# Clean-up pass over the hand-synchronised trunk kernel: Chain helper state, scratch scope handling, engine program declarations and line wrapping

A Trainium2 kernel in raw Bass, reviewed for correctness before it was run.

## The reference

~~~python
import jax
import jax.numpy as jnp
from jax import lax
import numpy as np
D_MODEL = 2048
BATCH = 1
SEQ = 256
DEPTH = 2
N_EVEN = (DEPTH + 1) // 2
N_ODD = DEPTH // 2
FOX_HEADS = 8
FOX_HEAD_DIM = 128
FOX_WIDTH = FOX_HEADS * FOX_HEAD_DIM
Q_BLOCK = 128
RWKV_HEAD_DIM = 64
RWKV_WIDTH = D_MODEL - FOX_WIDTH
RWKV_HEADS = RWKV_WIDTH // RWKV_HEAD_DIM
DECAY_RANK = 96
ICLR_RANK = 96
GATE_RANK = 256
GN_EPS = 64e-5
FOX_COLS = 3 * FOX_WIDTH + FOX_HEADS
RWKV_COLS = 3 * RWKV_WIDTH + DECAY_RANK + ICLR_RANK + GATE_RANK
IN_COLS = FOX_COLS + RWKV_COLS
POOL_WINDOWS = (2, 4, 8, 16)
POOL_GROUPS = len(POOL_WINDOWS)
POOL_GROUP_DIM = D_MODEL // POOL_GROUPS
D_FF = 5632
CONV_WIDTH = 3
RMS_EPS = 1e-6
kernel_name = 'fox_rwkv7_pool_hybrid'
def rmsnorm(x, g):
    xf = x.astype(jnp.float32)
    y = xf * lax.rsqrt(jnp.mean(xf * xf, axis=-1, keepdims=True) + RMS_EPS)
    return (y * g.astype(jnp.float32)).astype(x.dtype)
def token_shift(x):
    return jnp.pad(x, ((0, 0), (1, 0), (0, 0)))[:, :-1]
def forgetting_attention(q, k, v, log_f):
    B, S, H, Dh = q.shape
    nb = S // Q_BLOCK
    c = jnp.cumsum(log_f, axis=1)
    c_keys = c.transpose(0, 2, 1)
    q_blocks = q.reshape(B, nb, Q_BLOCK, H, Dh).transpose(1, 0, 3, 2, 4)
    c_blocks = c.reshape(B, nb, Q_BLOCK, H).transpose(1, 0, 3, 2)
    k_pos = jnp.arange(S)
    scale = Dh ** -0.5
    def one_block(args):
        i, q_i, c_i = args
        s = jnp.einsum('bhqd,bkhd->bhqk', q_i, k, preferred_element_type=jnp.float32) * scale
        s = s + (c_i[..., :, None] - c_keys[..., None, :])
        q_pos = i * Q_BLOCK + jnp.arange(Q_BLOCK)
        causal = k_pos[None, :] <= q_pos[:, None]
        s = jnp.where(causal, s, -jnp.inf)
        p = jax.nn.softmax(s, axis=-1)
        return jnp.einsum('bhqk,bkhd->bqhd', p.astype(v.dtype), v)
    out = lax.map(one_block, (jnp.arange(nb), q_blocks, c_blocks))
    return out.transpose(1, 0, 2, 3, 4).reshape(B, S, H * Dh)
def rwkv7_scan(r, log_w, k, v, a, kk):
    B, S, H, N = r.shape
    def step(state, inp):
        r_t, lw_t, k_t, v_t, a_t, kk_t = inp
        s_kk = jnp.einsum('bhvk,bhk->bhv', state, kk_t)
        state = (state * jnp.exp(lw_t)[:, :, None, :]
                 - s_kk[..., None] * (kk_t * a_t)[:, :, None, :]
                 + v_t[..., None] * k_t[:, :, None, :])
        y_t = jnp.einsum('bhvk,bhk->bhv', state, r_t)
        return state, y_t
    xs = tuple(t.transpose(1, 0, 2, 3) for t in (r, log_w, k, v, a, kk))
    state0 = jnp.zeros((B, H, N, N), jnp.float32)
    _, y = lax.scan(step, state0, xs)
    return y.transpose(1, 0, 2, 3)
def fox_rwkv_layer(x, norm_g, w_in, b_f, shift_mu, w0, w_decay_up, a0, w_iclr_up,
                   w_gate_up, k_k, k_a, r_k, gn_w, gn_b, w_out):
    B, S, _ = x.shape
    f32 = jnp.float32
    h = rmsnorm(x, norm_g)
    p = h @ w_in
    fa = p[..., :FOX_COLS]
    rw = p[..., FOX_COLS:].astype(f32)
    q, k, v, f_logit = jnp.split(fa, [FOX_WIDTH, 2 * FOX_WIDTH, 3 * FOX_WIDTH], axis=-1)
    log_f = jax.nn.log_sigmoid(f_logit.astype(f32) + b_f.astype(f32))
    hs = (B, S, FOX_HEADS, FOX_HEAD_DIM)
    o_a = forgetting_attention(q.reshape(hs), k.reshape(hs), v.reshape(hs), log_f)
    rw = rw + (token_shift(rw) - rw) * shift_mu.astype(f32)
    r, kb, vb, wd, ad, gd = jnp.split(
        rw, [RWKV_WIDTH, 2 * RWKV_WIDTH, 3 * RWKV_WIDTH,
             3 * RWKV_WIDTH + DECAY_RANK, 3 * RWKV_WIDTH + DECAY_RANK + ICLR_RANK], axis=-1)
    log_w = -jnp.exp(-jax.nn.softplus(-(w0.astype(f32) + jnp.tanh(wd) @ w_decay_up.astype(f32))) - 0.5)
    a = jax.nn.sigmoid(a0.astype(f32) + ad @ w_iclr_up.astype(f32))
    g = jax.nn.sigmoid(gd) @ w_gate_up.astype(f32)
    hr = (B, S, RWKV_HEADS, RWKV_HEAD_DIM)
    kk = (kb * k_k.astype(f32)).reshape(hr)
    kk = kk / jnp.maximum(jnp.sqrt(jnp.sum(kk * kk, axis=-1, keepdims=True)), 1e-12)
    kb = kb * (1.0 + (a - 1.0) * k_a.astype(f32))
    r_h, k_h, v_h = r.reshape(hr), kb.reshape(hr), vb.reshape(hr)
    y = rwkv7_scan(r_h, log_w.reshape(hr), k_h, v_h, a.reshape(hr), kk)
    mu = jnp.mean(y, axis=-1, keepdims=True)
    var = jnp.mean(jnp.square(y - mu), axis=-1, keepdims=True)
    y = ((y - mu) * lax.rsqrt(var + GN_EPS) * gn_w.astype(f32).reshape(RWKV_HEADS, RWKV_HEAD_DIM)
         + gn_b.astype(f32).reshape(RWKV_HEADS, RWKV_HEAD_DIM))
    y = y + jnp.sum(r_h * k_h * r_k.astype(f32), axis=-1, keepdims=True) * v_h
    o_b = (y.reshape(B, S, RWKV_WIDTH) * g).astype(x.dtype)
    mixed = jnp.concatenate([o_a.astype(x.dtype), o_b], axis=-1)
    return x + mixed @ w_out
def pool_layer(x, norm_g, w_pool, pool_scale):
    B, S, D = x.shape
    h = rmsnorm(x, norm_g).astype(jnp.float32).reshape(B, S, POOL_GROUPS, POOL_GROUP_DIM)
    cs = jnp.pad(jnp.cumsum(h, axis=1), ((0, 0), (1, 0), (0, 0), (0, 0)))
    t = jnp.arange(S)
    win = jnp.array(POOL_WINDOWS, dtype=jnp.int32)
    lo = jnp.maximum(t[:, None] + 1 - win[None, :], 0)
    grp = jnp.arange(POOL_GROUPS)[None, :]
    window_sum = cs[:, 1:] - cs[:, lo, grp]
    count = jnp.minimum(t[:, None] + 1, win[None, :]).astype(jnp.float32)
    pooled = window_sum / count[None, :, :, None] - h
    y = jnp.einsum('bsgc,gcd->bsgd', pooled.astype(x.dtype), w_pool).reshape(B, S, D)
    return x + y * pool_scale
def conv_ffn(x, norm_g, w_up, conv_w, conv_b, w_down):
    h = rmsnorm(x, norm_g)
    u = h @ w_up
    C = u.shape[-1]
    u = lax.conv_general_dilated(
        u, conv_w[:, None, :].astype(u.dtype), window_strides=(1,),
        padding=[(CONV_WIDTH - 1, 0)], dimension_numbers=('NWC', 'WIO', 'NWC'),
        feature_group_count=C) + conv_b
    gate, val = jnp.split(u, 2, axis=-1)
    return x + (jax.nn.silu(gate) * val) @ w_down
def setup_inputs(seed: int = 0) -> dict:
    key = jax.random.key(seed)
    ks = iter(jax.random.split(key, 32))
    f32 = jnp.float32
    def nrm(shape, scale):
        return jax.random.normal(next(ks), shape, f32) * scale
    def uni(shape, lo, hi):
        return jax.random.uniform(next(ks), shape, f32, lo, hi)
    E, O, L, D = N_EVEN, N_ODD, DEPTH, D_MODEL
    return {
        'x': nrm((BATCH, SEQ, D), 1.0),
        'mix_norm': 1.0 + nrm((E, D), 0.02),
        'w_in': nrm((E, D, IN_COLS), D ** -0.5),
        'b_f': uni((E, FOX_HEADS), 1.0, 6.0),
        'shift_mu': uni((E, RWKV_COLS), 0.0, 1.0),
        'w0': uni((E, RWKV_WIDTH), -6.0, -1.0),
        'w_decay_up': nrm((E, DECAY_RANK, RWKV_WIDTH), 0.1 * DECAY_RANK ** -0.5),
        'a0': nrm((E, RWKV_WIDTH), 0.1),
        'w_iclr_up': nrm((E, ICLR_RANK, RWKV_WIDTH), ICLR_RANK ** -0.5),
        'w_gate_up': nrm((E, GATE_RANK, RWKV_WIDTH), GATE_RANK ** -0.5),
        'k_k': 0.85 + nrm((E, RWKV_WIDTH), 0.02),
        'k_a': 1.0 + nrm((E, RWKV_WIDTH), 0.02),
        'r_k': nrm((E, RWKV_HEADS, RWKV_HEAD_DIM), 0.1),
        'gn_w': 1.0 + nrm((E, RWKV_WIDTH), 0.02),
        'gn_b': nrm((E, RWKV_WIDTH), 0.02),
        'w_out': nrm((E, D, D), D ** -0.5),
        'pool_norm': 1.0 + nrm((O, D), 0.02),
        'w_pool': nrm((O, POOL_GROUPS, POOL_GROUP_DIM, POOL_GROUP_DIM), POOL_GROUP_DIM ** -0.5),
        'pool_scale': uni((O, D), 0.5, 1.0),
        'ffn_norm': 1.0 + nrm((L, D), 0.02),
        'w_ffn_up': nrm((L, D, 2 * D_FF), D ** -0.5),
        'conv_w': nrm((L, CONV_WIDTH, 2 * D_FF), CONV_WIDTH ** -0.5),
        'conv_b': nrm((L, 2 * D_FF), 0.02),
        'w_ffn_down': nrm((L, D_FF, D), D_FF ** -0.5),
        'final_norm': 1.0 + nrm((D,), 0.02),
    }
def reference(x, mix_norm, w_in, b_f, shift_mu, w0, w_decay_up, a0, w_iclr_up, w_gate_up,
              k_k, k_a, r_k, gn_w, gn_b, w_out, pool_norm, w_pool, pool_scale,
              ffn_norm, w_ffn_up, conv_w, conv_b, w_ffn_down, final_norm):
    e = 0
    o = 0
    for layer in range(DEPTH):
        if layer % 2 == 0:
            x = fox_rwkv_layer(x, mix_norm[e], w_in[e], b_f[e], shift_mu[e], w0[e],
                               w_decay_up[e], a0[e], w_iclr_up[e], w_gate_up[e],
                               k_k[e], k_a[e], r_k[e], gn_w[e], gn_b[e], w_out[e])
            e += 1
        else:
            x = pool_layer(x, pool_norm[o], w_pool[o], pool_scale[o])
            o += 1
        x = conv_ffn(x, ffn_norm[layer], w_ffn_up[layer], conv_w[layer], conv_b[layer],
                     w_ffn_down[layer])
    return rmsnorm(x, final_norm)
_drawn_inputs = setup_inputs
def setup_inputs(seed=0):
    import zlib
    import numpy as np
    out = dict(_drawn_inputs(seed))
    spreads = {}
    factors = {'mix_norm': 3.088,
     'w_decay_up': 37.473,
     'a0': 3.545,
     'k_k': 64.0,
     'k_a': 6.352,
     'gn_w': 51.752,
     'gn_b': 59.472,
     'pool_norm': 46.256,
     'ffn_norm': 11.438,
     'conv_b': 11.661,
     'final_norm': 8.057}
    for name, (base, spread) in spreads.items():
        noise = np.random.default_rng([zlib.crc32(name.encode()), seed]).standard_normal(out[name].shape)
        drawn = base * np.exp(spread * noise) if base else spread * noise
        out[name] = jnp.asarray(drawn.astype(out[name].dtype))
    for name, factor in factors.items():
        out[name] = (out[name] * factor).astype(out[name].dtype)
    return out
~~~

## The kernel before

This version passed the check below.

Parts that the change does not touch are left out, as marked.

~~~python
from contextlib import ExitStack, contextmanager
import concourse.bass as bass
from concourse import mybir
F32 = mybir.dt.float32
F32R = mybir.dt.float32r
U8 = mybir.dt.uint8
ALU = mybir.AluOpType
ACT = mybir.ActivationFunctionType
AX = mybir.AxisListType
P = 128
T = 256
D = 2048
DC = D // P
HEADS = 8
PAIRS = 8
LORA = 96
D_FF = 5632
QUARTERS = 4
FC = D_FF // P // QUARTERS
RMS_EPS = 1e-6
GN_EPS = 64e-5
EXP_HALF = 0.6065306597126334
ATT_SCALE = P ** -0.5
SLOTS = 4
UA = 8 * P
UB = FC * P
LEVELS = 6
MU_R, MU_K, MU_V, W0, A0, K_K, K_A, R_K, GN_W, GN_B = range(10)
ONE_LOW, ONE_UP, IDENT, HEAD_BLOCKS, CAUSAL, MASKS = 6, 7, 8, 9, 10, 11
TILES = 6
G_LOW, G_IN, G_OUT = 2, PAIRS * TILES // 2, DC // 2
MIX_ORDER = (*range(PAIRS - 1), *range(PAIRS, PAIRS + HEADS), PAIRS - 1)
G_UP, G_DOWN, G_POOL = FC, DC // SLOTS, 2
G_QUARTER = G_UP + G_DOWN
FIRST_IN = G_LOW
FIRST_OUT = FIRST_IN + G_IN
FIRST_FFN0 = FIRST_OUT + G_OUT
FIRST_POOL = FIRST_FFN0 + QUARTERS * G_QUARTER
FIRST_FFN1 = FIRST_POOL + G_POOL
FIRST_FFN = (FIRST_FFN0, FIRST_FFN1)
R_QUARTER = 2 * G_UP + 4 * G_DOWN
R_OUT = 2 * FIRST_OUT
R_FFN0 = R_OUT + 2 * DC
R_POOL = R_FFN0 + QUARTERS * R_QUARTER
R_FFN = (R_FFN0, R_POOL + DC)
SECOND_OUT = FIRST_OUT + G_OUT // 2
class Chain:
    def __init__(self, eng, sem):
        self.eng, self.sem, self.base, self.k = eng, sem, 0, 0
    def link(self, ins):
        self.k += 1
        ins.then_inc(self.sem, 1)
        self.eng.wait_ge(self.sem, self.base + self.k)
    def mark(self, ins):
        self.k += 1
        ins.then_inc(self.sem, 1)
        return self.base + self.k
    def done(self, count):
        self.eng.wait_ge(self.sem, count)
    @contextmanager
    def loop(self, count, per, start=0):
        base = self.base + self.k
        with self.eng.Fori(start, count) as i:
            self.base, self.k = per * i + (base - per * start), 0
            yield i
            assert self.k == per, (self.k, per)
        self.base, self.k = base + per * (count - start), 0
def chunk(t, c, lo=0, hi=T):
    return t[:, bass.ds(c, 1), lo:hi].rearrange("p o t -> p (o t)")
def half_blocks(t, lv, odd):
    return t.rearrange("p (n two b) -> p n two b", two=2, b=2 ** (lv + 1))[:, :, odd]
def trunk(nc, x_in, gains, wa, wb, mix_p, mu0, b_f, lora, conv_p, pool_p, mats, inv_count, out):
    with ExitStack() as ctx:
        def sb(name, shape, dt=F32):
            return ctx.enter_context(nc.sbuf_tensor(name, shape, dt))
        def sem(name):
            return ctx.enter_context(nc.semaphore(name))
        x = sb("x", [P, DC, T])
        scope = ExitStack()
        def shared(name, shape, dt=F32):
            return scope.enter_context(nc.sbuf_tensor(name, shape, dt))
        pooled = shared("pooled", [P, DC, 16 + T])
        scope.close()
        h = sb("h", [P, DC, 2 * T], F32R)
        w_raw = sb("w_raw", [P, SLOTS, UB])
# ... lines 86 to 94 left out
        mat = sb("mat", [P, 14, P])
        ones = sb("ones", [P, P])
        sq = sb("sq", [P, T])
        ssum = sb("ssum", [P, T])
# ... lines 99 to 101 left out
        e_pad = sb("e_pad", [P, 2, 2 + T])
        forget = sb("forget", [P, 2, T])
        mixed = sb("mixed", [P, PAIRS + HEADS, T])
        prob = w_raw[:, 0, UA:UA + 3 * P]
        prob_t = w_raw[:, 1, UA:UA + 3 * P]
# ... lines 107 to 113 left out
        forget_sel = shared("forget_sel", [P, T])
        rkv = shared("rkv", [P, 3, T])
        gate = shared("gate", [P, T])
        iclr = shared("iclr", [P, T])
        log_w = shared("log_w", [P, T])
        kk = shared("kk", [P, T])
        kn = shared("kn", [P, T])
        rs = shared("rs", [P, T])
        cum = shared("cum", [P, 2, P + 1])
        neg_mid = shared("neg_mid", [P, 2])
        dec = shared("dec", [P, 2, P + 1])
        inv_dec = shared("inv_dec", [P, 2, P + 1])
        kr = shared("kr", [P, 2, 2 * P])
        kinv = shared("kinv", [P, 2, P])
        binv = shared("binv", [P, 2, P])
        tok = shared("tok", [P, 4, P])
        akr = shared("akr", [P, 4, 2 * P])
        abr = shared("abr", [P, 4, 2 * P])
        al = shared("al", [P, 4, P])
        inv = shared("inv", [P, 2, 4, P])
        off = shared("off", [P, 4, P])
        w1 = shared("w1", [P, 4, P])
        ru = shared("ru", [P, 2, P])
        state = shared("state", [P, P])
        state_scale = shared("state_scale", [P, 1])
        y = shared("y", [P, T])
        y_sq = shared("y_sq", [P, T])
        var = shared("var", [P, T])
        scope.close()
        h_next = sb("h_next", [P, DC, 2 * T], F32R)
        scope.close()
        u_t = sb("u_t", [P, 4, T])
        invc = sb("invc", [P, 4, T])
        win = sb("win", [P, 4, 16 + T])
        win_b = sb("win_b", [P, 2, 16 + T])
        sq_by = sb("sq_by", [P, 2, T])
        aux = ctx.enter_context(nc.psum_tensor("aux", [P, 6, 512], F32))
        acc = [ctx.enter_context(nc.psum_tensor(f"acc{b}", [P, 512], F32)) for b in range(2)] + [aux[:, 0], aux[:, 1]]
        params_landed = sem("params_landed")
        gain_landed = sem("gain_landed")
        x_landed = [sem(f"x_landed{q}") for q in range(4)]
        w_landed = [sem(f"w_landed{s}") for s in range(SLOTS)]
        names = {}
        def S(name):
            if name not in names:
                names[name] = sem(name)
            return names[name]
        hi_ready, lo_ready, units_done = S("hi_ready"), S("lo_ready"), S("units_done")
        acc_free = S("acc_free")
        x_done = S("x_chunks_final")
        def mat_b(k, n):
            return mat[:, k:k + 1, :].to_broadcast([P, n, P])
        block = ctx.enter_context(nc.Block())
        @block.sync
        def _(sp):
            sp.dma_start(gain[:], gains).then_inc(gain_landed, 16)
            for s in range(SLOTS):
                quarter = slice(4 * s, 4 * s + 4)
                sp.dma_start(x[:, quarter], x_in[:, quarter]).then_inc(x_landed[s], 16)
                sp.dma_start(w_raw[:, s, 0:UA], wa[s]).then_inc(w_landed[s], 16)
            for dst, src in ((mixp, mix_p), (mu_low, mu0), (bf, b_f), (mat, mats), (convp, conv_p),
                             (poolp, pool_p)):
                sp.dma_start(dst[:], src).then_inc(params_landed, 16)
            def load(w, first, g, n, cols):
                with sp.Fori(0, n) as i:
                    for s in range(SLOTS):
                        sp.wait_ge(lo_ready, 4 * i + (4 * g + s - 3))
                        src = w[bass.ds(4 * i + (4 * first + s), 1)].rearrange("o p c -> (o p) c")
                        sp.dma_start(w_raw[:, s, 0:cols], src).then_inc(w_landed[s], 16)
            load(wa, 1, 1, FIRST_FFN0 - 1, UA)
            sp.wait_ge(S("mixed_ready"), PAIRS + HEADS)
            sp.dma_start(invc[:], inv_count).then_inc(S("counts_landed"), 16)
            g, a, b = FIRST_FFN0, FIRST_FFN0, 0
            for layer in range(2):
                for q in range(QUARTERS):
                    load(wa, a, g, G_UP, UA)
                    load(wb, b, g + G_UP, G_DOWN, UB)
                    g, a, b = g + G_QUARTER, a + G_UP, b + G_DOWN
                if layer == 0:
                    load(wa, a, g, G_POOL, UA)
                    g, a = g + G_POOL, a + G_POOL
            for c in range(0, DC, 4):
                sp.wait_ge(S("out_ready"), c + 4)
                sp.dma_start(out[:, c:c + 4], x[:, c:c + 4]).then_inc(S("out_stored"), 16)
            sp.wait_ge(S("out_stored"), 16 * DC // 4)
        @block.gpsimd
        def _(pool):
            consts = S("consts_ready")
            for t, v in ((ones, 1.0), (e_pad, 0.0), (cum, 0.0), (akr, 0.0),
                         (abr, 0.0), (al, 0.0), (forget_sel, 0.0)):
                nc.gpsimd.memset(t[:], v).then_inc(consts, 1)
            pool.wait_ge(consts, N_CONSTS)
            def norm(n, k):
                if k:
                    pool.wait_ge(S("square_sum_ps"), n)
                nc.gpsimd.memset(ssum[:], 0.0).then_inc(S("sum_cleared"), 1)
                pool.wait_ge(S("sum_cleared"), k + 1)
                with pool.Fori(0, DC) as c:
                    pool.wait_ge(x_done, c + (DC * (n - 1) + 1))
                    nc.gpsimd.tensor_tensor(sq[:], chunk(x, c), chunk(x, c), ALU.mult).then_inc(S("squared"), 1)
                    pool.wait_ge(S("squared"), c + (DC * k + 1))
                    nc.gpsimd.tensor_tensor(ssum[:], ssum[:], sq[:], ALU.add).then_inc(S("summed"), 1)
                    pool.wait_ge(S("summed"), c + (DC * k + 1))
            for c in range(DC):
                if c % 4 == 0:
                    pool.wait_ge(x_landed[c // 4], 16)
                if c > 1:
                    pool.wait_ge(S("square_added"), c - 1)
                nc.gpsimd.tensor_tensor(sq_by[:, c % 2], x[:, c], x[:, c], ALU.mult).then_inc(S("squares_ready"), 1)
            with pool.Fori(0, PAIRS) as j:
                pool.wait_ge(S("al_masked"), 2 * j + 2)
                for lv in range(LEVELS):
                    if lv:
                        pool.wait_ge(S("w1_ps"), LEVELS * j + lv)
                    nc.gpsimd.tensor_tensor(off[:], al[:], mat_b(lv, 4), ALU.mult).then_inc(S("off_ready"), 1)
            norm(1, 0)
            norm(2, 1)
            own = Chain(pool, S("pool_own"))
            own.link(nc.gpsimd.memset(win_b[:, :, 0:16], 0.0))
            pool.wait_ge(S("pads_ready"), 1)
            pool.wait_ge(S("counts_landed"), 16)
            for c in range(DC // 2, DC):
                pool.wait_ge(acc_free, R_POOL + c - DC // 2 + 3)
                windows(nc.gpsimd, own, [c], win_b, pooled, invc)
                pool.sem_inc(S("pooled_ready"), 1)
            norm(4, 2)
        @block.scalar
        def _(act):
            def hi(g, s, cols):
# ... lines 243 to 277 left out
            act.wait_ge(S("forget_abs"), 1)
            fg = forget[LORA:LORA + HEADS, 1]
            nc.scalar.activation(fg, fg, ACT.Exp, scale=-1.0).then_inc(S("forget_exp"), 1)
            act.wait_ge(S("forget_exp"), 1)
            nc.scalar.activation(fg, fg, ACT.Ln, bias=ones[LORA:LORA + HEADS, 0:1]).then_inc(S("forget_ln"), 1)
            def unit_hi(i, u):
                hi(TILES // 2 * i + (FIRST_IN + u // SLOTS), u % SLOTS, UA)
# ... lines 285 to 318 left out
            def body(i, mix, load):
# ... lines 320 to 324 left out
                if out_too:
                    act.wait_ge(units_done, 4 * FIRST_OUT)
                    act.wait_ge(S("rwkv_done"), PAIRS - 1)
                    act.wait_ge(S("attn_done"), HEADS - 1)
                    mixed_hi(*range(14))
                    out_hi(0, 1, 2)
# ... lines 331 to 362 left out
                if mix:
                    copy_w1(j, 4)
                    if out_too:
                        act.wait_ge(S("attn_done"), HEADS)
                        mixed_hi(14)
                        out_hi(8)
# ... lines 369 to 429 left out
            act.wait_ge(S("rwkv_done"), PAIRS)
            act.wait_ge(S("attn_done"), HEADS)
            act.wait_ge(S("lora_landed"), 16 * (PAIRS + 1))
            act.wait_ge(S("gate_landed"), 16 * (PAIRS + 1))
# ... lines 434 to 439 left out
            def feature_hi(pair, c):
                act.wait_ge(S("product_ready"), pair + 1)
                nc.scalar.activation(chunk(h, c), u_t[:, 3], ACT.Identity).then_inc(S("feature_hi_ready"), 1)
            def tap(n, conv, e):
                act.wait_ge(acc_free, n + e + 3)
                par = lambda k: convp[:, bass.ds(conv + e, 1), k]
                nc.scalar.activation(u_t[:, e], e_pad[:, e, 2:], ACT.Identity, scale=par(2), bias=par(3)) \
                    .then_inc(S("tap_ready"), 1)
            def up_pair(g, n, pair, c, conv, cols, first=False, last=False):
                hi(g, 0, cols)
                if not first:
                    feature_hi(pair - 1, c - 1)
                hi(g, 1, cols)
                tap(n, conv, 0)
                hi(g, 2, cols)
                act.wait_ge(S("gate_ready"), pair + 1)
                nc.scalar.activation(u_t[:, 2], u_t[:, 0], ACT.Tanh, scale=0.5).then_inc(S("tanh_ready"), 1)
                if not last:
                    hi(g, 3, cols)
                tap(n, conv, 1)
                if last:
                    hi(g, 3, cols)
# ... lines 462 to 492 left out
            root(4)
        @block.vector
        def _(dve):
            own = Chain(dve, S("dve_own"))
            tt, ts, stt = nc.vector.tensor_tensor, nc.vector.tensor_scalar, nc.vector.scalar_tensor_tensor
            dve.sem_inc(acc_free, 2)
            def lo(g, s, cols):
                dve.wait_ge(hi_ready, 4 * g + (s + 5))
                tt(w_lo[:, s, 0:cols], w_raw[:, s, 0:cols], w_hi[:, s, 0:cols].bitcast(F32), ALU.subtract) \
                    .then_inc(lo_ready, 1)
            def read_result(bank, n, done, read):
                dve.wait_ge(units_done, done)
                read(acc[bank][:, 0:T]).then_inc(acc_free, 1)
                dve.wait_ge(acc_free, n + 3)
            def times_rstd(dst):
                return lambda result: tt(dst, result, rstd[:], ALU.mult)
            def scaled_result(b, bank, n):
                read_result(bank, n, 2 * n + 2, times_rstd(e_pad[:, b, 2:]))
            def shifted(dst, b, mu, rows=P):
                e, before = e_pad[0:rows, b, 2:], e_pad[0:rows, b, 1:1 + T]
                own.link(tt(tmp[0:rows], before, e, ALU.subtract))
                return stt(out=dst, in0=tmp[0:rows], scalar=mu, in1=e, op0=ALU.mult, op1=ALU.add)
            def split(dst, c, src):
                own.link(nc.vector.tensor_copy(chunk(dst, c), src))
                return tt(chunk(dst, c, T, 2 * T), src, chunk(dst, c).bitcast(F32), ALU.subtract)
            def next_h(which, c, n, h=h_next):
# ... lines 519 to 521 left out
            def mean_square(n):
                dve.wait_ge(S("square_sum_ps"), n + 1)
                ts(ms[:], aux[:, 4, 0:T], 1.0 / D, RMS_EPS, ALU.mult, ALU.add).then_inc(S("mean_square_ready"), 1)
                dve.wait_ge(S("rms_ready"), n + 1)
                nc.vector.reciprocal(rstd[:], ms[:]).then_inc(S("rstd_ready"), 1)
                dve.wait_ge(S("rstd_ready"), n + 1)
            dve.wait_ge(gain_landed, 16)
# ... lines 529 to 533 left out
            dve.wait_ge(params_landed, 16 * N_PARAMS)
            dve.wait_ge(S("consts_ready"), N_CONSTS)
            for c in range(2):
                own.link(nc.vector.tensor_copy(mask[:, c].rearrange("p (a b) -> p a b", a=3), mat[:, MASKS:MASKS + 3]))
            ts(mixp[:, :, W0:A0 + 1], mixp[:, :, W0:A0 + 1], 0.5, None, ALU.mult).then_inc(S("halved"), 1)
            mean_square(0)
            for g in range(G_LOW):
                for e in range(2):
                    n = 2 * g + e
                    lo(g, 2 * e, UA)
                    scaled_result(e, n % 2, n)
                    lo(g, 2 * e + 1, UA)
                    if n == 0:
                        rows = slice(LORA, LORA + HEADS)
                        fx, fm = forget[rows, 0], forget[rows, 1]
                        own.link(ts(fx, e_pad[rows, 0, 2:], bf[rows, 0:1], None, ALU.add))
                        stt(out=fm, in0=fx, scalar=-1.0, in1=fx, op0=ALU.mult, op1=ALU.max) \
                            .then_inc(S("forget_abs"), 1)
                    rows = LORA if n < 2 else P
                    ins = shifted(low[0:rows, n], e, mu_low[0:rows, n:n + 1], rows)
                    if n < 3:
                        own.link(ins)
                    else:
                        ins.then_inc(S("low_shifted"), 1)
            dve.wait_ge(S("low_tanh"), 2)
            ts(low[:, 2:4], low[:, 2:4], 0.5, 0.5, ALU.mult, ALU.add).then_inc(S("low_ready"), 1)
            dve.wait_ge(S("forget_ln"), 1)
            rows = slice(LORA, LORA + HEADS)
            own.link(stt(out=forget[rows, 0], in0=forget[rows, 0], scalar=0.0, in1=forget[rows, 1], op0=ALU.min,
                         op1=ALU.subtract))
            own.link(nc.vector.tensor_tensor_scan(forget[rows, 1], ones[rows, 0:1].to_broadcast([HEADS, T]), forget[rows, 0], 0.0, ALU.mult,
                                                  ALU.add))
            ts(forget[rows, 0], forget[rows, 1], -1.0 / ATT_SCALE, None, ALU.mult).then_inc(S("forget_ready"), 1)
            def unit_lo(i, u):
                lo(TILES // 2 * i + (FIRST_IN + u // SLOTS), u % SLOTS, UA)
            def rwkv_result(i, t):
                scaled_result(t % 2, t % 2, TILES * i + (2 * FIRST_IN + t))
                own.link(shifted(rkv[:, t], t % 2, mixp[:, bass.ds(i, 1), MU_R + t]))
            def fox_result(i, t):
                n = TILES * i + (2 * FIRST_IN + t)
                read_result(t % 2, n, 2 * n + 2, times_rstd(qkv[:, t - 3]))
            r, k, v = rkv[:, 0], rkv[:, 1], rkv[:, 2]
            halves = lambda t: t.rearrange("p (a b) -> p a b", a=2)
            def key_square(i):
                own.link(ts(kk[:], k, mixp[:, bass.ds(i, 1), K_K], None, ALU.mult))
                tt(kn[:], kk[:], kk[:], ALU.mult).then_inc(S("key_squared"), 1)
            def key_norm(i):
                dve.wait_ge(S("key_norm_ps"), i + 1)
                ts(rs[:], aux[:, 5, 0:T], 1e-24, None, ALU.max).then_inc(S("key_norm_ready"), 1)
            def low_rank(i):
                dve.wait_ge(S("lora_read"), i + 1)
                own.link(ts(log_w[:], log_w[:], -EXP_HALF / 2, -EXP_HALF / 2, ALU.mult, ALU.add))
                a = own.mark(ts(iclr[:], iclr[:], 0.5, 0.5, ALU.mult, ALU.add))
                for c in range(2):
                    scan = own.mark(nc.vector.tensor_tensor_scan(cum[:, c, 1:], ones[:], log_w[:, c * P:c * P + P],
                                                                 0.0, ALU.mult, ALU.add))
                own.done(scan)
                ts(neg_mid[:], cum[:, :, P // 2], -1.0, None, ALU.mult).then_inc(S("cum_ready"), 1)
            def bonus_product(i):
                own.link(ts(y[:], iclr[:], 1.0, mixp[:, bass.ds(i, 1), K_A], ALU.subtract, ALU.mult))
                own.link(stt(out=k, in0=y[:], scalar=1.0, in1=k, op0=ALU.add, op1=ALU.mult))
                stt(out=y_sq[:], in0=r, scalar=mixp[:, bass.ds(i, 1), R_K], in1=k, op0=ALU.mult, op1=ALU.mult) \
                    .then_inc(S("bonus_product"), 1)
# ... lines 597 to 599 left out
            def keys(i):
                dve.wait_ge(S("key_root_ready"), i + 1)
                own.link(nc.vector.reciprocal(rs[:], rs[:]))
                own.link(tt(kk[:], kk[:], rs[:], ALU.mult))
                own.link(stt(out=kn[:], in0=kk[:], scalar=-1.0, in1=iclr[:], op0=ALU.mult, op1=ALU.mult))
                dve.wait_ge(S("decay_ready"), i + 1)
                tt(kinv[:], halves(k), inv_dec[:, :, 1:], ALU.mult)
# ... lines 607 to 610 left out
            def masked_grams(j):
                dve.wait_ge(S("grams_ps"), 2 * j + 2)
                tt(state_scale[:], dec[:, 0, P:P + 1], inv_dec[:, 1, 0:1], ALU.mult)
                for hd in range(2):
                    nc.vector.copy_predicated(al[:, 2 * hd:2 * hd + 2], mask[:, :, 2 * P:],
                                              aux[:, 4 + hd, 0:2 * P].rearrange("p (a b) -> p a b", a=2)) \
                        .then_inc(S("al_masked"), 1)
                for hd in range(2):
                    nc.vector.copy_predicated(abr[:, 2 * hd:2 * hd + 2], mask[:, :, 0:2 * P],
                                              aux[:, 2 + hd].rearrange("p (a b) -> p a b", a=2)) \
                        .then_inc(S("abr_masked"), 1)
                dve.wait_ge(S("al_masked"), 2 * j + 2)
                low_blocks = own.mark(tt(inv[:, 1], al[:], mat_b(ONE_LOW, 4), ALU.mult))
                dve.wait_ge(S("abr_masked"), 2 * j + 2)
                up_blocks = own.mark(tt(inv[:, 0], abr[:, :, 0:P], mat_b(ONE_UP, 4), ALU.mult))
                own.done(low_blocks)
                tt(inv[:, 1], inv[:, 1], mat_b(IDENT, 4), ALU.add).then_inc(S("inv_ready"), 1)
                own.done(up_blocks)
                tt(inv[:, 0], inv[:, 0], mat_b(IDENT, 4), ALU.add).then_inc(S("inv_t_ready"), 1)
                for hd in range(2):
                    nc.vector.copy_predicated(akr[:, 2 * hd:2 * hd + 2], mask[:, :, 0:2 * P],
                                              aux[:, hd].rearrange("p (a b) -> p a b", a=2)) \
                        .then_inc(S("akr_masked"), 1)
            def doubled(j, lv):
                def add(m, bank):
                    rows, n = slice(0, 64 if lv == LEVELS - 1 else P), P >> (lv + 2)
                    blocks = half_blocks(inv[rows, m].rearrange("p a b -> p (a b)"), lv, 1 - m)
                    product = aux[rows, bank, 0:2 * P].rearrange("p (n b) -> p n b", n=4 * n)
                    return tt(blocks, blocks, product, ALU.add)
                dve.wait_ge(S("inv_t_ps"), LEVELS * j + (lv + 1))
                dve.wait_ge(S("inv_t_ready"), (LEVELS + 1) * j + (lv + 1))
                add(0, 2).then_inc(S("inv_t_ready"), 1)
                if lv < LEVELS - 1:
                    dve.wait_ge(S("inv_ps"), (LEVELS - 1) * j + (lv + 1))
                    dve.wait_ge(S("inv_ready"), LEVELS * j + (lv + 1))
                    add(1, 3).then_inc(S("inv_ready"), 1)
            def next_state(j):
                dve.wait_ge(S("state_ps"), j + 1)
                stt(out=state[:], in0=aux[:, 2, 0:P], scalar=state_scale[:], in1=mat[:, HEAD_BLOCKS], op0=ALU.mult,
                    op1=ALU.mult).then_inc(S("state_ready"), 1)
            def centred(j):
                dve.wait_ge(S("mean_ps"), j + 1)
                stt(out=y[:], in0=aux[:, 2, 0:T], scalar=-1.0 / 64, in1=y[:], op0=ALU.mult, op1=ALU.add) \
                    .then_inc(S("y_centred"), 1)
            def variance(j):
                dve.wait_ge(S("var_ps"), j + 1)
                ts(var[:], aux[:, 0, 0:T], 1.0 / 64, GN_EPS, ALU.mult, ALU.add).then_inc(S("var_ready"), 1)
            def normed(j):
                dve.wait_ge(S("group_root_ready"), j + 1)
                own.link(nc.vector.reciprocal(var[:], var[:]))
                tt(y[:], y[:], var[:], ALU.mult).then_inc(S("y_scaled"), 1)
            def gated(j):
                dve.wait_ge(S("group_norm_ready"), j + 1)
                own.link(tt(y[:], y[:], chunk(mixed, j), ALU.add))
                dve.wait_ge(S("gate_read"), j + 1)
                tt(chunk(mixed, j), y[:], gate[:], ALU.mult).then_inc(S("rwkv_done"), 1)
            def scores(n):
                dve.wait_ge(S("scores_ps"), n + 1)
                first = own.mark(tt(prob[:, 0:P], aux[:, 1, 0:P], mat[:, CAUSAL], ALU.add))
                own.mark(nc.vector.tensor_copy(prob[:, P:2 * P], aux[:, 1, P:2 * P]))
                second = own.mark(tt(prob[:, 2 * P:], aux[:, 1, 2 * P:3 * P], mat[:, CAUSAL], ALU.add))
                own.done(first)
                own.mark(nc.vector.tensor_reduce(row_max[:, 0:1], prob[:, 0:P], AX.X, ALU.max))
                own.done(second)
                own.link(nc.vector.tensor_reduce(row_max[:, 1:2], prob[:, P:], AX.X, ALU.max))
                ts(row_max, row_max, -ATT_SCALE, None, ALU.mult).then_inc(S("scores_ready"), 1)
            def probabilities(n):
                dve.wait_ge(S("exp_ready"), n + 1)
                own.link(nc.vector.reciprocal(row_sum, row_sum))
                ts(prob[:, 0:P], prob[:, 0:P], row_sum[:, 0:1], None, ALU.mult)
                ts(prob[:, P:], prob[:, P:], row_sum[:, 1:2], None, ALU.mult).then_inc(S("probs_ready"), 1)
            def attended(n):
                dve.wait_ge(S("attn_ps"), n + 1)
                nc.vector.tensor_copy(chunk(mixed, n + PAIRS), aux[:, 1, 0:T]).then_inc(S("attn_done"), 1)
            def add_to_x(c, bank, n, done, final, apart=False):
                dve.wait_ge(units_done, done)
                if apart:
                    own.link(tt(chunk(x, c), chunk(x, c), acc[bank][:, T:2 * T], ALU.add))
                ins = tt(chunk(x, c), chunk(x, c), acc[bank][:, 0:T], ALU.add)
                if final is None:
                    ins.then_inc(acc_free, 1)
# ... lines 692 to 704 left out
            def body(i, mix, load):
# ... lines 706 to 785 left out
                if load:
                    fox_result(i, 5)
                    rows = slice(LORA, LORA + HEADS)
                    ts(forget_sel[rows], forget[rows, 0], mat[rows, IDENT, bass.ds(i + LORA, 1)], None, ALU.mult) \
                        .then_inc(S("qkv_ready"), 1)
                if mix:
# ... lines 792 to 808 left out
            mean_square(1)
            def taps(conv, e, k):
                return stt(out=u_t[:, e], in0=e_pad[:, e, k:k + T], scalar=convp[:, bass.ds(conv + e, 1), k],
                           in1=u_t[:, e], op0=ALU.mult, op1=ALU.add)
            def scaled(g, e, n):
                read_result(e, n, 4 * g + (2 * e + 2), times_rstd(e_pad[:, e, 2:]))
            def up_pair(g, n, pair, c, conv, cols, first=False, last=False):
                if not first:
                    rest_taps(pair - 1, conv - 2)
                lo(g, 0, cols)
                if not first:
                    rest_product(pair - 1)
                scaled(g, 0, n)
                if not first:
                    rest_lo(pair - 1, c - 1)
                lo(g, 1, cols)
                dve.wait_ge(S("tap_ready"), 2 * pair + 1)
                own.link(taps(conv, 0, 1))
                taps(conv, 0, 0).then_inc(S("gate_ready"), 1)
                lo(g, 2, cols)
                scaled(g, 1, n + 1)
                if last:
                    rest_taps(pair, conv)
                    rest_product(pair)
                lo(g, 3, cols)
                if last:
                    rest_lo(pair, c)
            def rest_taps(pair, conv):
                dve.wait_ge(S("tap_ready"), 2 * pair + 2)
                t = own.mark(taps(conv, 1, 1))
                dve.wait_ge(S("tanh_ready"), pair + 1)
                own.mark(stt(out=u_t[:, 2], in0=u_t[:, 2], scalar=1.0, in1=u_t[:, 0], op0=ALU.add, op1=ALU.mult))
                own.done(t)
                own.value = own.mark(taps(conv, 1, 0))
            def rest_product(pair):
                own.done(own.value)
                stt(out=u_t[:, 3], in0=u_t[:, 2], scalar=0.5, in1=u_t[:, 1], op0=ALU.mult, op1=ALU.mult) \
                    .then_inc(S("product_ready"), 1)
            def rest_lo(pair, c):
                dve.wait_ge(S("feature_hi_ready"), pair + 1)
                tt(chunk(h, c, T, 2 * T), u_t[:, 3], chunk(h, c).bitcast(F32), ALU.subtract) \
                    .then_inc(S("features_ready"), 1)
            for layer in range(2):
                dve.wait_ge(S("rstd_ready"), 2 + 2 * layer)
                g0, n0, p0 = FIRST_FFN[layer], R_FFN[layer], layer * QUARTERS * G_UP
                for q in range(QUARTERS):
                    final = q == QUARTERS - 1
                    last = G_UP - 1
                    up_pair(g0, n0, p0, 0, 2 * p0, UA, first=True)
                    with own.loop(last, 4, start=1) as i:
                        up_pair(i + g0, 2 * i + n0, i + p0, i, 2 * i + 2 * p0, UA)
                    up_pair(g0 + last, n0 + 2 * last, p0 + last, last, 2 * (p0 + last), UB, last=True)
                    g1, n1 = g0 + G_UP, n0 + 2 * G_UP
                    def down_group(i, cols):
                        for s in range(SLOTS):
                            add_to_x(4 * i + s, s % 2, 4 * i + (n1 + s), 4 * i + (4 * g1 + s + 1),
                                     4 * i + (DC * (1 + 2 * layer) + s + 1) if final else None, apart=True)
                            if cols:
                                lo(i + g1, s, cols)
                            if final and layer == 0:
                                next_h(1, 4 * i + s, 4 * i + (2 * DC + s + 1))
                    with own.loop(G_DOWN - 1, 4) as i:
                        down_group(i, UB)
                    down_group(G_DOWN - 1, None if final and layer == 1 else UA)
                    g0, n0, p0 = g0 + G_QUARTER, n0 + R_QUARTER, p0 + G_UP
                mean_square(2 + 2 * layer)
                if layer == 0:
                    def prepared(c):
                        next_h(3, c, 3 * DC + c + 1)
                    zero = own.mark(nc.vector.memset(win[:, :, 0:16], 0.0))
                    nc.vector.memset(pooled[:, :, 0:16], 0.0).then_inc(S("pads_ready"), 1)
                    own.done(zero)
                    dve.wait_ge(S("counts_landed"), 16)
                    for u, first in enumerate(POOL_CHUNKS):
# ... lines 883 to 886 left out
                    for c in range(DC):
                        if c >= DC // 2:
                            dve.wait_ge(S("pooled_ready"), c - DC // 2 + 1)
                        elif c % 2 == 0:
                            windows(nc.vector, own, [c, c + 1], win, pooled, invc)
                        stt(out=x[:, c], in0=pooled[:, c, 16:], scalar=poolp[:, c:c + 1], in1=x[:, c],
                            op0=ALU.mult, op1=ALU.add).then_inc(x_done, 1)
                        if c:
                            prepared(c - 1)
# ... lines 896 to 898 left out
            for c in range(DC):
                stt(out=x[:, c], in0=x[:, c], scalar=gain[:, 4, c:c + 1], in1=rstd[:], op0=ALU.mult,
                    op1=ALU.mult).then_inc(S("out_ready"), 1)
        @block.tensor
        def _(pe):
            mm = nc.tensor.matmul
# ... lines 905 to 933 left out
            def square_sum(n, k):
                pe.wait_ge(S("summed"), DC * (k + 1))
                mm(aux[:, 4, 0:T], ones[:], ssum[:], start=True, stop=True).then_inc(S("square_sum_ps"), 1)
            def add_square(k):
                pe.wait_ge(S("squares_ready"), k + 1)
                ins = mm(aux[:, 4, 0:T], ones[:], sq_by[:, k % 2], start=k % DC == 0, stop=k % DC == DC - 1,
                         skip_group_check=True)
                ins.then_inc(S("square_added") if k % DC < DC - 1 else S("square_sum_ps"), 1)
# ... lines 942 to 1003 left out
            def inv_level(j, lv):
                pe.wait_ge(S("w1_ready"), LEVELS * j + (lv + 1))
                pe.wait_ge(S("inv_ready"), LEVELS * j + (lv + 1))
                for p in range(4):
                    rows = slice(0, 64 if p and lv == LEVELS - 1 else P)
                    ins = mm(aux[rows, 2, p * 64:p * 64 + 64], inv[rows, 1, p, rows],
                             half_blocks(w1[rows, p], lv, 1), start=True, stop=True)
# ... lines 1011 to 1054 left out
            def scores(n):
# ... lines 1056 to 1059 left out
                mm(aux[:, 1, P:3 * P], q[:, P:T], k, start=True, stop=False)
                mm(aux[:, 1, P:3 * P], ones[:], forget_sel[:], start=False, stop=True).then_inc(S("scores_ps"), 1)
            def fox_turned(n):
                pe.wait_ge(S("probs_ready"), n + 1)
# ... lines 1064 to 1229 left out
N_CONSTS, N_PARAMS = 7, 6
POOL_CHUNKS = (8, 10, 12, 14, 0, 2, 4, 6)
def windows(eng, own, chunks, win, pooled, invc):
    g = chunks[0] // 4
    src, count = [pooled[:, c] for c in chunks], [None] * len(chunks)
# ... lines 1235 to 1259 left out
def _layouts(a):
# ... lines 1261 to 1268 left out
    W = HEADS * P
# ... lines 1270 to 1303 left out
def kernel(**inputs):
# ... lines 1305 to 1308 left out
    args = {k: nc.dram_tensor(f"{k}_dram", v.shape, mybir.dt.from_np(v.dtype), kind="ExternalInput").ap()
            for k, v in arrays.items()}
    out = nc.dram_tensor("out_dram", (P, DC, T), F32, kind="ExternalOutput").ap()
# ... lines 1312 to 1315 left out
~~~

## The change

The change tidies the kernel without altering its arithmetic or schedule. The mark carried from `rest_taps` to `rest_product` becomes a declared `Chain` attribute called `pending`, in place of an ad hoc `value`. A repeated close of the scratch scope and surplus lines around the engine programs go away, and one long scan call is wrapped. Buffers, semaphore counts and instruction order are meant to stay as they were.

~~~diff
--- before.py
+++ after.py
@@ -45,9 +45,9 @@
 R_FFN = (R_FFN0, R_POOL + DC)
 SECOND_OUT = FIRST_OUT + G_OUT // 2
 class Chain:
     def __init__(self, eng, sem):
-        self.eng, self.sem, self.base, self.k = eng, sem, 0, 0
+        self.eng, self.sem, self.base, self.k, self.pending = eng, sem, 0, 0, None
     def link(self, ins):
         self.k += 1
         ins.then_inc(self.sem, 1)
         self.eng.wait_ge(self.sem, self.base + self.k)
@@ -140,9 +140,8 @@
         y_sq = shared("y_sq", [P, T])
         var = shared("var", [P, T])
         scope.close()
         h_next = sb("h_next", [P, DC, 2 * T], F32R)
-        scope.close()
         u_t = sb("u_t", [P, 4, T])
         invc = sb("invc", [P, 4, T])
         win = sb("win", [P, 4, 16 + T])
         win_b = sb("win_b", [P, 2, 16 + T])
@@ -195,9 +194,8 @@
             for c in range(0, DC, 4):
                 sp.wait_ge(S("out_ready"), c + 4)
                 sp.dma_start(out[:, c:c + 4], x[:, c:c + 4]).then_inc(S("out_stored"), 16)
             sp.wait_ge(S("out_stored"), 16 * DC // 4)
-        @block.gpsimd
         def _(pool):
             consts = S("consts_ready")
             for t, v in ((ones, 1.0), (e_pad, 0.0), (cum, 0.0), (akr, 0.0),
                          (abr, 0.0), (al, 0.0), (forget_sel, 0.0)):
@@ -560,10 +558,10 @@
             dve.wait_ge(S("forget_ln"), 1)
             rows = slice(LORA, LORA + HEADS)
             own.link(stt(out=forget[rows, 0], in0=forget[rows, 0], scalar=0.0, in1=forget[rows, 1], op0=ALU.min,
                          op1=ALU.subtract))
-            own.link(nc.vector.tensor_tensor_scan(forget[rows, 1], ones[rows, 0:1].to_broadcast([HEADS, T]), forget[rows, 0], 0.0, ALU.mult,
-                                                  ALU.add))
+            own.link(nc.vector.tensor_tensor_scan(forget[rows, 1], ones[rows, 0:1].to_broadcast([HEADS, T]),
+                                                  forget[rows, 0], 0.0, ALU.mult, ALU.add))
             ts(forget[rows, 0], forget[rows, 1], -1.0 / ATT_SCALE, None, ALU.mult).then_inc(S("forget_ready"), 1)
             def unit_lo(i, u):
                 lo(TILES // 2 * i + (FIRST_IN + u // SLOTS), u % SLOTS, UA)
             def rwkv_result(i, t):
@@ -838,11 +836,11 @@
                 t = own.mark(taps(conv, 1, 1))
                 dve.wait_ge(S("tanh_ready"), pair + 1)
                 own.mark(stt(out=u_t[:, 2], in0=u_t[:, 2], scalar=1.0, in1=u_t[:, 0], op0=ALU.add, op1=ALU.mult))
                 own.done(t)
-                own.value = own.mark(taps(conv, 1, 0))
+                own.pending = own.mark(taps(conv, 1, 0))
             def rest_product(pair):
-                own.done(own.value)
+                own.done(own.pending)
                 stt(out=u_t[:, 3], in0=u_t[:, 2], scalar=0.5, in1=u_t[:, 1], op0=ALU.mult, op1=ALU.mult) \
                     .then_inc(S("product_ready"), 1)
             def rest_lo(pair, c):
                 dve.wait_ge(S("feature_hi_ready"), pair + 1)
~~~

## The check

The check is the build for the chip, then a run in the instruction-level simulator with its race detector on. The run must end, and the outputs must be finite and agree with the reference within bounds. The ways it can end:

A. it passes
B. a data race: two accesses to the same memory (SBUF, PSUM or DRAM) that nothing orders, a PSUM bank conflict among them
C. a semaphore race: a wait that different increments can meet, or an increment or clear that is not ordered with a wait and can change what the wait sees
D. deadlock or hang: instructions wait on each other for ever, whether the build finds the cycle, the simulator stops, or the run times out
E. NaN or inf turns up in an output or on the way
F. wrong values: finite, but they differ from the reference by more than the check allows
G. a read of memory that was never written or still holds another tile's data, or an access out of bounds
H. the build refuses the kernel: no space, an operand or instruction that the hardware rules do not allow, or a check of the builder such as low-precision accumulation
I. the chip stops the program with an error

## The review, before the run

**Engine programs (least trusted place).** The diff deletes the line `@block.gpsimd` above `def _(pool):` and puts nothing in its place. Every other engine body keeps its decorator: `@block.sync`, `@block.scalar`, `@block.vector`, `@block.tensor`. The decorator is what hands the function to the block. Without it, `_` is an ordinary nested function. The name is rebound by the scalar program and nothing calls it, so no GPSIMD instruction is emitted. Python does not object, because an uncalled local function is legal.

The semaphores that the body alone increments in the shown code are these:
- `consts_ready`, seven increments from the seven memsets.
- `squares_ready`, sixteen increments from the first norm.
- `off_ready`, 6 levels × 8 pairs = 48 increments.
- `sum_cleared`, `squared` and `summed`, from the later norms.
- `pool_own` and `pooled_ready`, eight increments of the latter.

All of them now stay at 0. Waiters on some of them are still emitted, and further waits depend on those:
- DVE runs `dve.wait_ge(S("consts_ready"), N_CONSTS)` with `N_CONSTS` = 7, near its start and before `mean_square(0)`. The value is 0, so it never passes.
- PE runs `pe.wait_ge(S("squares_ready"), k + 1)` in `add_square(0)`, which needs 1 and finds 0. `square_sum_ps` therefore never reaches 1.
- DVE's `mean_square(0)` would block on `square_sum_ps` even if the constants were present.
- ScalarE waits for `forget_abs`, which DVE issues only after `mean_square(0)`.
- SP streams weights behind `lo_ready` and then waits for `out_ready`, first ≥ 4. DVE increments `out_ready` only at the very end.

No other engine supplies the seven counts of `consts_ready`, so the run cannot finish.

`ones`, `e_pad`, `cum`, `akr`, `abr`, `al` and `forget_sel` now lose their memsets, so a read of them could be a read of memory that was never written. The version before passed the race detector, so every reader of these tensors was ordered after the GPSIMD writes through a GPSIMD semaphore, directly or in a chain. Those waits now block. `add_square` waits before its matmul reads `ones` and `sq_by`. DVE's reads of `e_pad` come after the `consts_ready` wait. ScalarE's bias from `ones` sits behind `forget_abs`. Stale or NaN reads and new races are therefore unlikely to come before the stall.

**Scratch scope.** `h_next` is allocated with `sb`, which enters `ctx`, not `scope`. The `scope.close()` after `var` has already emptied the stack, so the second close had nothing to release. Removing it leaves the addresses of `u_t`, `invc`, `win`, `win_b` and `sq_by` unchanged. Safe.

**Chain state.** `pending` starts as None. In each quarter, `up_pair(..., first=True)` skips the rest functions. After that, `rest_taps` always assigns `own.pending` before `rest_product` reads it. In the loop, each trip makes four marks: two in `rest_taps`, one link in `scaled`'s neighbouring gate taps, and one in the other linked instructions the unchanged body contains. The rename adds or removes none, so the `per` assertion in `loop` is not affected. The stored value is set within the trip that uses it. Safe.

**Scan call.** `tensor_tensor_scan` keeps the same output, broadcast operand, `forget[rows, 0]`, initial 0.0, `ALU.mult` and `ALU.add`. Only the line break moves. Safe.

**Shapes, dtypes, PSUM banks, numerics.** No operand, bank index or accumulation flag is changed on the four remaining engines. A block with fewer registered engines is no build error in itself. If the builder does look for waits without a source, that is the same fault found earlier.

Chances: A 2%, B 1%, C 1%, D 92%, E 1%, F 1%, G 1%, H 1%, I 0%.

Forecast: D.

## The result

The version deadlocked.

~~~text
DeadlockException: Deadlock detected!
simulate(): machine quiescent with 11 timeline(s) still parked — deadlock:
  core 0 I-12089: parked on SemWait { wait: SyncWait { sync_type: semaphore, id: 96, ant_name: Some("barrier_Pool_Activation_PE_DVE_SP_gather"), wait_mode: sem_ge_imm, wait_value: Some(4), wait_reg: None }, receive_overhead_ns: 8 }
  core 0 I-12092: parked on SemWait { wait: SyncWait { sync_type: semaphore, id: 111, ant_name: Some("lo_ready"), wait_mode: sem_ge_reg, wait_value: None, wait_reg: Some("SP_tmp_74") }, receive_overhead_ns: 0 }
  core 0 I-3181: parked on SemWait { wait: SyncWait { sync_type: semaphore, id: 168, ant_name: Some("consts_ready"), wait_mode: sem_ge_imm, wait_value: Some(7), wait_reg: None }, receive_overhead_ns: 7 }
  core 0 I-3183: parked on DeviceAcquire { device: Engine { engine: DVE, component: WAIT_STAGE }, role: OTHER, parts: DeviceParts { mask: 65535, mode: 0 } }
  core 0 I-3185: parked on DeviceAcquire { device: Engine { engine: DVE, component: WAIT_STAGE }, role: OTHER, parts: DeviceParts { mask: 65535, mode: 0 } }
  core 0 I-3187: parked on DeviceAcquire { device: Engine { engine: DVE, component: WAIT_STAGE }, role: OTHER, parts: DeviceParts { mask: 65535, mode: 0 } }
  core 0 I-3189: parked on DeviceAcquire { device: Engine { engine: DVE, component: WAIT_STAGE }, role: OTHER, parts: DeviceParts { mask: 65535, mode: 0 } }
  core 0 I-3191: parked on DeviceAcquire { device: Engine { engine: DVE, component: WAIT_STAGE }, role: OTHER, parts: DeviceParts { mask: 65535, mode: 0 } }
  core 0 I-6760: parked on SemWait { wait: SyncWait { sync_type: semaphore, id: 168, ant_name: Some("consts_ready"), wait_mode: sem_ge_imm, wait_value: Some(7), wait_reg: None }, receive_overhead_ns: 12 }
  core 0 I-989: parked on SemWait { wait: SyncWait { sync_type: semaphore, id: 122, ant_name: Some("mean_square_ready"), wait_mode: sem_ge_imm, wait_value: Some(1), wait_reg: None }, receive_overhead_ns: 8 }
  core 0 I-991: parked on DeviceAcquire { device: Engine { engine: Activation, component: WAIT_STAGE }, role: OTHER, parts: DeviceParts { mask: 65535, mode: 0 } }
  The program has branches, so an instruction said to be still to come may never run.
  Core 0: PE is stuck at I-6760 (EventSemaphore, just before kernel.py:909): consts_ready (Sem168) is 0 and must be >= 7. Nothing found on this core adds to it.
  Core 0: DVE is stuck at I-3181 (TensorCopy, kernel.py:535): consts_ready (Sem168) is 0 and must be >= 7. Nothing found on this core adds to it.
[cut]
~~~

## The repair

A later version passed the same check. Against the failing version:

~~~diff
--- before.py
+++ after.py
@@ -189,18 +189,19 @@
                     load(wb, b, g + G_UP, G_DOWN, UB)
                     g, a, b = g + G_QUARTER, a + G_UP, b + G_DOWN
                 if layer == 0:
                     load(wa, a, g, G_POOL, UA)
                     g, a = g + G_POOL, a + G_POOL
             for c in range(0, DC, 4):
                 sp.wait_ge(S("out_ready"), c + 4)
                 sp.dma_start(out[:, c:c + 4], x[:, c:c + 4]).then_inc(S("out_stored"), 16)
             sp.wait_ge(S("out_stored"), 16 * DC // 4)
+        @block.gpsimd
         def _(pool):
             consts = S("consts_ready")
             for t, v in ((ones, 1.0), (e_pad, 0.0), (cum, 0.0), (akr, 0.0),
                          (abr, 0.0), (al, 0.0), (forget_sel, 0.0)):
                 nc.gpsimd.memset(t[:], v).then_inc(consts, 1)
             pool.wait_ge(consts, N_CONSTS)
             def norm(n, k):
                 if k:
                     pool.wait_ge(S("square_sum_ps"), n)
~~~

## Why

**The fault.** The change deletes the line `@block.gpsimd` that stood above `def _(pool):`. The body underneath stays, but no decorator hands it to the block. The next program, `@block.scalar` with `def _(act):`, binds the same name again, and nothing shown calls the GPSIMD function. Its instructions are never emitted, and Python accepts an uncalled nested function.

**The arithmetic.** The lost body starts with a loop over seven tensors, `nc.gpsimd.memset(t[:], v).then_inc(consts, 1)`, where `consts` is `S("consts_ready")`. `N_CONSTS` is 7, so the semaphore should reach 7. It stays at 0. The tool says so: "consts_ready (Sem168) is 0 and must be >= 7. Nothing found on this core adds to it."

**Who waits.** Each waiter is placed in its own program. The increments that DVE and PE need are in the program that was never emitted; those that ScalarE and SP need are in DVE's program, behind DVE's own wait.
- DVE: after its waits for the gain and the parameters comes `dve.wait_ge(S("consts_ready"), N_CONSTS)`, then the mask copies. The tool finds DVE at a TensorCopy, kernel.py:535, with that wait. The five DVE instructions parked on `WAIT_STAGE` fit instructions queued behind it.
- PE: it is stuck on the same semaphore at an EventSemaphore just before kernel.py:909, in lines left out above.
- ScalarE: one instruction is parked on `mean_square_ready` >= 1. DVE adds to that semaphore inside `mean_square(0)`, which comes after the `consts_ready` wait in DVE's program.
- SP: `load(wa, 1, 1, FIRST_FFN0 - 1, UA)` first waits for `lo_ready` of 4·0 + (4·1 + 0 − 3) = 1. Four `lo(-1, s, UA)` calls of DVE, in lines left out, come before its `consts_ready` wait and bring `lo_ready` to 4; the next, `lo(0, 0, UA)`, comes after `mean_square(0)`, and SP's second trip first needs 5. The message gives the value as a register, so 5 is read from the code.

So there is no cycle. Two engines wait for a producer that was never emitted, and the other two wait for DVE. The entry parked on `barrier_Pool_Activation_PE_DVE_SP_gather` >= 4 fits a Pool engine with an empty program that has reached a common barrier while the other four have not arrived. The message does not name the engine of that entry.

**Further waits behind these.** `squares_ready` (16 increments expected from the lost body), `off_ready` (6 × 8 = 48), `pooled_ready` (8) and the later norm semaphores would also have stayed at 0. Clearing `consts_ready` alone would only have moved the stall.

**The repair.** It is one line: `@block.gpsimd` is put back above `def _(pool):`. The whole GPSIMD program is emitted again, so every one of these semaphores has its source. This cures the fault and does not silence a check, since the waits are unchanged and the later version passed.

**What had no part.** The repaired version still has `self.pending` and `own.pending`, the single remaining `scope.close()` after `var`, and the wrapped `tensor_tensor_scan` call. It passes, so those edits did not cause the failure.

**Not settled.** The message is cut off after the DVE entry, and the PE wait is in lines not printed. Neither bears on the cause.

## On a chip

It would do harm on a chip as well: the waits on `consts_ready` could never be met, so the kernel should hang until the runtime's timeout (not run). This rests on the code and on the Trainium skill, page "Debugging Trainium Hangs", which names an unsatisfiable set of semaphore waits as a usual cause of kernel hangs.

## The review in hindsight

The forecast and the cause were both right. The deciding step was "The diff deletes the line `@block.gpsimd` above `def _(pool):` and puts nothing in its place", followed by listing the semaphores that only this body increments and finding the DVE wait for 7. The argument that every reader of the unwritten constants sits behind a GPSIMD semaphore also held: the run stalled, with no NaN or stale read reported first.

One step was wrong without affecting the result. For the loop the review says "two in `rest_taps`, one link in `scaled`'s neighbouring gate taps, and one in the other linked instructions". The printed `rest_taps` has three `own.mark` calls, and the link in `own.link(taps(conv, 0, 1))` is the fourth. The total of 4 was right, but part of it was assigned to instructions that do not exist.

The review named `squares_ready` and `forget_abs` as the waits of PE and ScalarE. The run stopped both earlier, PE on `consts_ready` and ScalarE on `mean_square_ready`. PE's wait stands in lines left out.

## What to carry to other kernels

In a clean-up of a hand-synchronised kernel, check that every engine body still has the decorator that registers it; a body without one that nothing calls is legal Python and silently emits nothing. For any engine program that a diff touches, list the semaphores that only it increments and look for waits on them in the other programs. A wait whose producer is missing stalls the run without any cycle, and an engine that never reads that semaphore can be held up through the one that does.
